# A change to a kernel

A Trainium2 kernel in Tile for eight cores. Each change is traced through the code before it is run; then its result is given, and at the end why.

## The inputs

From the reference program:

~~~python
D_MODEL = 1024
BATCH = 1
SEQ = 512
DEPTH = 1
POOL_WINDOWS = (2, 4, 8, 16)
N_POOL_GROUPS = 4
POOL_WIDTH = D_MODEL // 2
POOL_GROUP = POOL_WIDTH // N_POOL_GROUPS
POOL_OUT_GROUP = D_MODEL // N_POOL_GROUPS
DN_HEADS = 8
DN_HEAD_DIM = 128
DN_WIDTH = DN_HEADS * DN_HEAD_DIM
CONV_K = 4
CHUNK = 64
D_FF = 4 * D_MODEL
PLE_DIM = 256
LN_EPS = 1e-5
RMS_EPS = 1e-6
L2_EPS = 1e-6
DEEPNORM_ALPHA = (2.0 * DEPTH) ** 0.25
DEEPNORM_BETA = (8.0 * DEPTH) ** -0.25
QKV_WIDTH = 3 * DN_WIDTH
IN_WIDTH = POOL_WIDTH + QKV_WIDTH + DN_WIDTH + DN_HEADS + DN_HEADS + 2 * D_MODEL
SPLIT_POINTS = (
    POOL_WIDTH,
    POOL_WIDTH + QKV_WIDTH,
    POOL_WIDTH + QKV_WIDTH + DN_WIDTH,
    POOL_WIDTH + QKV_WIDTH + DN_WIDTH + DN_HEADS,
    POOL_WIDTH + QKV_WIDTH + DN_WIDTH + 2 * DN_HEADS,
    POOL_WIDTH + QKV_WIDTH + DN_WIDTH + 2 * DN_HEADS + D_MODEL,
)
kernel_name = "hybrid_pool_gdn_deepnorm_ple"
_first_inputs = setup_float32
_narrow_inputs = setup_float32
~~~

The reference program's inputs, by name, type and shape, before any split over the cores:

~~~text
x: bfloat16 [1, 512, 1024]
p: bfloat16 [1, 1, 512, 256]
ln_in_g: bfloat16 [1024]
ln_in_b: bfloat16 [1024]
w_in: bfloat16 [1, 1024, 6672]
pool_w: bfloat16 [1, 4, 128, 256]
pool_scale: bfloat16 [1, 1024]
conv_w: bfloat16 [1, 4, 3072]
a_log: bfloat16 [1, 8]
dt_bias: bfloat16 [1, 8]
o_norm_w: bfloat16 [1, 128]
w_out: bfloat16 [1, 1024, 1024]
ln1_g: bfloat16 [1, 1024]
ln1_b: bfloat16 [1, 1024]
w_up: bfloat16 [1, 1024, 4096]
w_down: bfloat16 [1, 4096, 1024]
ple_gate_w: bfloat16 [1, 1024, 1024]
ple_proj_w: bfloat16 [1, 256, 1024]
ln2_g: bfloat16 [1, 1024]
ln2_b: bfloat16 [1, 1024]
~~~

## The kernel

This version passes the check below. Parts that the changes do not touch are left out, as marked.

~~~python
import numpy as np
import ml_dtypes
from concourse import mybir
import concourse.bass as bass
from concourse.libnrt import PhysicalAddress, get_dma_mask_from_physical, logical_to_physical_core_id
BF = mybir.dt.bfloat16
F32 = mybir.dt.float32
I32 = mybir.dt.int32
AF = mybir.ActivationFunctionType
OP = mybir.AluOpType
ALPHA = 2.0 ** 0.25
GROUPS = [list(range(8))]
LEVELS = [1, 2, 4, 8, 16, 32, 64]
def input_shard_spec():
    c8 = ("core_a", "core_b", "hbm")
    return {
        "w_up": (None, None, "hbm"),
        "w_down": (None, "hbm", None),
        "pool_w": (None, ("core_a", "core_b"), None, "hbm"),
        "pool_scale": (None, c8),
        "a_log": (None, c8),
        "dt_bias": (None, c8),
    }
def _tables():
    bf = ml_dtypes.bfloat16
    i = np.arange(128)
    j = i[:, None]
    f = i[None, :]
    ident = (j == f).astype(np.float32)
    neg = np.where(f < j, -1e30, 0.0)
    masks = []
    for b in LEVELS:
        same = (j // (2 * b)) == (f // (2 * b))
        masks.append(np.where(same & (j % (2 * b) < b) & (f % (2 * b) >= b), -1.0, 0.0))
    hi = np.float32(np.asarray(ALPHA, np.float32).astype(bf))
    lo = np.float32(ALPHA) - hi
    cb = np.concatenate([ident, neg] + masks + [ident * hi, ident * lo], axis=1).astype(bf)
    utri = (j <= f).astype(np.float32)
    j2 = np.where(j % 64 == f % 64, 0.5, 0.0).astype(np.float32)
    j4 = np.where(j % 32 == f % 32, 0.25, 0.0).astype(np.float32)
    ft = np.concatenate([utri, j2, j4], axis=1)
    band = []
    for w in (2, 4, 8, 16):
        d = f - j
        first = np.where((d >= 0) & (d < w), 1.0 / np.minimum(f + 1, w), 0.0) - ident
        rest = np.where((d >= 0) & (d < w), 1.0 / w, 0.0) - ident
        d2 = f + 128 - j
        prev = np.where((d2 >= 0) & (d2 < w), 1.0 / w, 0.0)
        band.append(np.concatenate([first, rest, prev], axis=1))
    band = np.stack(band).astype(bf)
    return cb, ft, band
class Plan:
    HOP = 0.17
    def __init__(self, ring):
        self.ops, self.ring, self.tiles = [], ring, {}
    def add(self, eng, dur, fn, deps=(), pr=5, grp=None, at=0.0):
        self.ops.append((eng, dur, fn, tuple(d for d in deps if d is not None), pr, grp, at))
        return len(self.ops) - 1
    def order(self):
        n = len(self.ops)
        end, free = [None] * n, {}
        left = {}
        for o in self.ops:
            if o[5] is not None:
                left[o[5]] = left.get(o[5], 0) + 1
        alloc, released, seq = [], {}, []
        todo = set(range(n))
        while todo:
            cand = []
            for i in todo:
                eng, dur, fn, deps, pr, grp, at = self.ops[i]
                if any(end[d] is None for d in deps):
                    continue
                t = max(free.get(eng, 0.0), at)
                for d in deps:
                    t = max(t, end[d] + (0.0 if self.ops[d][0] == eng == "P" else 0.06 if self.ops[d][0] == eng else self.HOP))
                if grp is not None and grp not in alloc and len(alloc) >= self.ring:
                    old = alloc[len(alloc) - self.ring]
# ... lines 79 to 93 stand in the diff
            if grp is not None:
                if grp not in alloc:
                    alloc.append(grp)
                left[grp] -= 1
                if left[grp] == 0:
                    released[grp] = t + dur
            seq.append((t, len(seq), i))
            todo.discard(i)
        return [i for t, k, i in sorted(seq)]
    def issue(self):
        for i in self.order():
            self.ops[i][2]()
def _phys(logical):
    return logical_to_physical_core_id(logical, 0, trn_type="TRN2")
def kernel(tc, ins, outs):
    nc = tc.nc
    V, A, T, G, S = nc.vector, nc.scalar, nc.tensor, nc.gpsimd, nc.sync
    cb_np, ft_np, band_np = _tables()
    cb_d = nc.inline_tensor(cb_np, "cb_tab")
    ft_d = nc.inline_tensor(ft_np, "ft_tab")
    bd_d = nc.inline_tensor(band_np, "bd_tab")
    NOSYNC = mybir.DependencyInfo(mybir.DependencyClass.NoSync, mybir.DependencyReason.DATA)
    SYNC = mybir.DependencyInfo(mybir.DependencyClass.Sync, mybir.DependencyReason.DATA)
    def after(a, b, info):
        tc.add_manual_dep(a.ins, b.ins.name, info, reason="order")
    state = {"load": None, "ops": []}
    def table(name):
        ins = A.preload_act_table_set(name)
        for o in state["ops"]:
            after(ins, o, NOSYNC)
        state["load"], state["ops"] = ins, []
    def act(out, in_, func, **kw):
        ins = A.activation(out, in_, func, **kw)
        if state["load"] is not None:
            after(ins, state["load"], NOSYNC)
        state["ops"].append(ins)
        return ins
    LNEXP, EXPTANH = "natural_log_exp_and_others", "exp_and_others"
    with tc.sbuf_pool(name="sb", bufs=1) as sb, tc.sbuf_pool(name="wk", bufs=2) as wk, \
            tc.psum_pool(name="pb", bufs=3) as pb, tc.psum_pool(name="pm", bufs=1) as pm, \
            tc.psum_pool(name="pd", bufs=1) as pd:
        smls = pd.tile([128, 512], F32, name="smls")
        bfs = pd.tile([128, 4, 256], BF, name="bfs")
        ring = {"sml": 0, "tiny": 0, "bf": 0}
        def turn(nm, n):
            i = ring[nm]
            ring[nm] = (i + 1) % n
            return i
        def shaped(ap, shape):
            n = int(np.prod(shape[1:]))
            ap = ap[:, 0:n]
            if len(shape) == 3:
                ap = ap.rearrange("p (a b) -> p a b", a=shape[1])
            if len(shape) == 4:
                ap = ap.rearrange("p (a b c) -> p a b c", a=shape[1], b=shape[2])
            return ap
        def big(shape=(128, 512), dt=F32):
            return pb.tile(list(shape), dt, name="big", tag="big")
        def m2t(ph, shape=(128, 512), dt=F32):
            return pm.tile(list(shape), dt, name=f"m2{ph}", tag=f"m2{ph}")
        def sml(shape, dt=F32):
            n = int(np.prod(shape[1:]))
            if n <= 8:
                o = 384 + 8 * turn("tiny", 16)
            else:
                o = 128 * turn("sml", 3)
            return shaped(smls[:, o:o + n], shape)
# ... lines 161 to 169 left out
        A.dma_start(out=cb[:, 0:128], in_=cb_d[:, 0:128])
        prA = sb.tile([16, 128], BF, name="prA")
        A.dma_start(out=prA[0:8, :], in_=ins["ln_in_g"].rearrange("(k p) -> k p", p=128))
        A.dma_start(out=prA[8:16, :], in_=ins["ln_in_b"].rearrange("(k p) -> k p", p=128))
# ... lines 174 to 194 left out
        A.dma_start(out=cb[:, 128:1408], in_=cb_d[:, 128:1408])
# ... lines 196 to 206 left out
        for ph in range(2):
# ... lines 208 to 212 left out
        def stream(dst, src):
# ... lines 214 to 216 left out
            last.append(ins_)
# ... lines 218 to 291 left out
        P = Plan(3)
# ... lines 293 to 304 left out
        def rstd(a, b):
            act(rs[:, a:b], mv[:, a:b, 1], AF.Ln, bias=eps5[:])
            act(rs[:, a:b], rs[:, a:b], AF.Exp, scale=-0.5)
# ... lines 308 to 317 left out
        def plan_turn(t, rd, pr, deps=()):
# ... lines 319 to 326 left out
        def plan_evac(ph, k, deps, pr):
            dst = hT[:, k, ph * 256:(ph + 1) * 256]
            def e0():
# ... lines 330 to 332 left out
                else:
                    A.activation(dst, src, AF.Identity, bias=gbT[:, 8 + k:9 + k], scale=gbT[:, k:k + 1])
# ... lines 335 to 348 left out
        gt = P.add("V", 0.08, lambda: V.tensor_copy(gbT[:], tpa[:]), [tg], 0)
# ... lines 350 to 354 left out
        pt_ = P.add("V", 0.08, lambda: V.tensor_copy(prT[:], fr["tpb"][:]), [tb_], 1)
# ... lines 356 to 368 left out
        t2 = plan_turn(2, rb, 2, ev.values())
        t3 = plan_turn(3, rb, 2, ev.values())
        eb = P.add("V", 0, lambda: None, [t2, t3])
# ... lines 372 to 382 left out
        def kexp():
            fr["ke"] = sb.tile([128, 256], F32, name="ke", tag="junk")
            ke = fr["ke"]
            act(ke[:], bt["kac"][:], AF.Exp, scale=-1.0)
            act(ke[:], ke[:], AF.Ln, bias=one1[:])
            act(ke[:], ke[:], AF.Exp, scale=-1.0)
        kl = P.add("A", 1.1, kexp, [a], 1, "kac")
        ka = P.add("V", 0.34, lambda: V.scalar_tensor_tensor(kT[:, 0:256], fr["ke"][:], 2.0, bt["kac"][:], OP.mult, OP.mult), [kl], 0, "kac")
# ... lines 391 to 407 left out
        def plan_rates(ph, deps, pr, lds=None):
# ... lines 409 to 419 left out
            def r2():
                A.activation(sa[:, ph], sv[:, ph], AF.Abs)
                act(sa[:, ph], sa[:, ph], AF.Exp, scale=-1.0)
                act(sa[:, ph], sa[:, ph], AF.Ln, bias=one1[:])
            a = P.add("A", 0.66, r2, [a], pr)
            ld = P.add("A", 1.28, lambda: table(EXPTANH), [a] + lds, pr) if lds else None
            b = P.add("V", 0.4, lambda: rates2(ph), [a], pr)
            return a, ld, b
        eb_ = []
        def plan_decay(ph, ld, pr):
# ... lines 430 to 435 left out
            a = P.add("V", 0.4, d0, [ld], pr)
# ... lines 437 to 448 left out
            def d3():
                act(ksc[:, :, c2], kin[:, :, c2], AF.Exp)
                for c in range(2):
                    cc = 2 * ph + c
                    act(E[:, cc, :], t["gbm"][:, c, :], AF.Exp, bias=ngc[:, cc:cc + 1])
            e = P.add("A", 0.75, d3, [c_], pr)
            eb_.append(P.add("A", 0.27, lambda: act(ebc[:, ph * 256:ph * 256 + 256], bt[f"gb{ph}"][:], AF.Exp), [b, c_], pr + 2, f"gb{ph}"))
            return e
        tanhs = []
        def half_proj(acc, w, lo, n_, pr, grp, at):
# ... lines 459 to 462 left out
            for h in range(lo, lo + n_, 256):
                for q in range(2):
                    a = P.add("P", 4 * mm(256), lambda h=h, q=q: pj(h, range(4 * q, 4 * q + 4)), [a] + list((ew if h else ev).values()), pr, grp, at=at)
            return a
        def plan_conv(w, n, dst, lo, n_, pr, nm, deps=(), ld=None, at=0.0, dd_=None):
# ... lines 468 to 486 left out
            def th():
                t["th"] = sb.tile([128, n_], BF, name=f"cth{n}", tag=f"xn{n % 2}")
                act(t["th"][:], bank("c")[:], AF.Tanh, scale=0.5)
            a = P.add("A", 0.48 if n_ == 512 else 0.27, th, [a, ld], pr, gc)
            tanhs.append(a)
            return P.add("V", 0.6 if n_ == 512 else 0.34, lambda: V.scalar_tensor_tensor(dst[:, cs], t["th"][:], 1.0, bank("c")[:], OP.add, OP.mult), [a], pr, gc)
        idb = ident.unsqueeze(1).to_broadcast([128, 2, 128])
        dms = {}
        def plan_keys(ph, kd, ed, pr):
            cs = slice(ph * 256, ph * 256 + 256)
            c2 = slice(2 * ph, 2 * ph + 2)
            t = {}
            def s0():
                t["sq"] = wk.tile([128, 256], BF, name="sqk")
                V.tensor_tensor(t["sq"][:], kT[:, cs], kT[:, cs], OP.mult)
            a = P.add("V", 0.2, s0, [kd], pr)
            def s1():
                t["KK"] = [sml([128, 128]) for _ in range(2)]
                for c in range(2):
                    sl = slice((2 * ph + c) * 128, (2 * ph + c + 1) * 128)
                    T.matmul(t["KK"][c], kT[:, sl], kT[:, sl], start=True, stop=True)
            b = P.add("P", 2 * mm(128), s1, [kd], pr)
            def s2():
                t["ssp"] = sml([128, 2])
                for c in range(2):
                    T.matmul(t["ssp"][:, c:c + 1], t["sq"][:, c * 128:(c + 1) * 128], ones[:], start=True, stop=True)
            a = P.add("P", 0.05, s2, [a, b], pr)
            def s3():
                V.tensor_scalar(ss[:, c2], t["ssp"], 4e-6, None, OP.add)
                V.reciprocal(sj[:, c2], ss[:, c2])
                V.tensor_tensor(sj[:, c2], sj[:, c2], ksc[:, 0, c2], OP.mult)
                V.tensor_tensor(kgs[:, c2], ksc[:, 2, c2], sj[:, c2], OP.mult)
            a = P.add("V", 0.55, s3, [a, ed], pr)
            sjd = a
            def s4():
                for c in range(2):
                    cc = 2 * ph + c
                    V.scalar_tensor_tensor(U0[:, cc, :], t["KK"][c], sj[:, cc:cc + 1], E[:, cc, :], OP.mult, OP.mult)
                for n in range(3):
                    V.tensor_tensor(D[:, n, c2, :], U0[:, c2, :], cb[:, (2 + n) * 128:(3 + n) * 128].unsqueeze(1).to_broadcast([128, 2, 128]), OP.mult)
            a = P.add("V", 1.15, s4, [a], pr)
            def s4b(n):
                G.tensor_tensor(D[:, n, c2, :], U0[:, c2, :], cb[:, (2 + n) * 128:(3 + n) * 128].unsqueeze(1).to_broadcast([128, 2, 128]), OP.mult)
            for n in range(3, 7):
                dms[ph, n] = P.add("G", 0.63, lambda n=n: s4b(n), [a], pr)
            def s5():
                inv[ph] = m2t(ph, (128, 2, 2, 128))
                for c in range(2):
                    T.matmul(inv[ph][:, 0, c, :], D[:, 0, 2 * ph + c, :], ident, start=True, stop=True)
            a = P.add("P", 2 * mm(128), s5, [a], pr)
            def s6():
                y0 = wk.tile([128, 2, 2, 128], BF, name=f"yz{ph}")
                V.tensor_tensor(y0[:, 1, :, :], inv[ph][:, 0, :, :], idb, OP.add)
                V.tensor_tensor(y0[:, 0, :, :], D[:, 0, c2, :], idb, OP.add)
                yz[ph] = y0
            return P.add("V", 0.55, s6, [a], pr), sjd
        def plan_level(ph, n, y, z, pr):
            t = {}
            def l0():
                t["o"] = yz[ph]
                for c in range(2):
                    T.matmul(inv[ph][:, 0, c, :], D[:, n, 2 * ph + c, :], t["o"][:, 1, c, :], start=True, stop=True)
            a = P.add("P", 2 * mm(128), l0, [y, dms.get((ph, n))], pr)
            def l1():
                t["P"] = wk.tile([128, 2, 128], BF, name=f"P{ph}")
                V.tensor_tensor(t["P"][:], inv[ph][:, 0, :, :], idb, OP.add)
            a = P.add("V", 0.34, l1, [a], pr)
            def l2():
                if n < 6:
                    for c in range(2):
                        T.matmul(inv[ph][:, 1, c, :], t["o"][:, 0, c, :], t["P"][:, c, :], start=True, stop=True)
                for c in range(2):
                    T.matmul(zt[ph][:, c, :], t["P"][:, c, :], t["o"][:, 0, c, :], start=True, stop=True)
            a = P.add("P", 4 * mm(128), l2, [a, z], pr)
            def l3():
                yz[ph] = wk.tile([128, 2, 2, 128], BF, name=f"yz{ph}")
                if n < 6:
# ... lines 564 to 574 stand in the diff
        Kg = sb.tile([128, 4, 128], BF, name="Kg")
        AT = sb.tile([128, 4, 128], BF, name="AT")
        qg = sb.tile([128, 512], BF, name="qg")
        eq = sb.tile([128, 4], F32, name="eq")
        kgs = sb.tile([128, 4], F32, name="kgs")
        tvs = [None, None]
        def plan_expand(ph, deps, pr):
            t = {}
            def e0():
                t["tk"] = bfr(512 + 256 * ph, [128, 2, 128])
                for c in range(2):
                    T.transpose(t["tk"][:, c, :], kT[:, (2 * ph + c) * 128:(2 * ph + c + 1) * 128], ident)
            a = P.add("P", 2 * mm(128), e0, deps, pr)
# ... lines 588 to 595 stand in the diff
            def q0():
                for c in range(4):
                    sl = slice(c * 128, (c + 1) * 128)
                    T.matmul(tile_of("QK", (128, 4, 128))[:, c, :], kT[:, sl], qT[:, sl], start=True, stop=True)
            b = P.add("P", 4 * mm(128), q0, [a] + deps, pr, "QK")
            def q1():
                t["sqq"] = sb.tile([128, 512], BF, name="sqq", tag="junk")
                A.activation(t["sqq"][:], qT[:], AF.Square)
            c_ = P.add("A", 0.53, q1, [a] + eb_, pr)
            def q2(c):
                V.scalar_tensor_tensor(AT[:, c, :], bt["QK"][:, c, :], sj[:, c:c + 1], E[:, c, :], OP.mult, OP.mult)
            r = [P.add("V", 0.26, lambda c=c: q2(c), [b], pr, "QK") for c in range(4)]
            r.append(P.add("G", 1.1, lambda: G.tensor_tensor(qg[:], qT[:], ebc[:], OP.mult), [a] + eb_, pr))
            def q3():
                t["qs"] = sml([128, 4])
                for c in range(4):
                    T.matmul(t["qs"][:, c:c + 1], t["sqq"][:, c * 128:(c + 1) * 128], ones[:], start=True, stop=True)
            d = P.add("P", 0.08, q3, [c_], pr)
            return r + [P.add("V", 0.07, lambda: V.tensor_scalar(eq[:], t["qs"], 1.28e-4, 5.12e-10, OP.mult, OP.add), [d], pr)]
        Gt = sb.tile([128, 4, 128], BF, name="Gt")
        uu = sb.tile([128, 4, 128], BF, name="uu")
        YA = sb.tile([128, 512], BF, name="YA")
        def plan_gates(c, ld, pr):
            nm = f"g{c}"
            t, a = {}, None
            def g0(ks):
                acc = tile_of(nm, (128, 384))
                for k in ks:
                    T.matmul(acc[:], hT[:, k, c * 128:(c + 1) * 128], w_t[:, k, :, :].rearrange("p a f -> p (a f)"), start=(k == 0), stop=(k == 7))
            for q in range(4):
                a = P.add("P", 2 * mm(384), lambda q=q: g0((2 * q, 2 * q + 1)), [a] + list(ev.values() if c < 2 else list(ew.values()) + tanhs), pr, nm, at=25.9)
            def g1():
                t["th"] = wk.tile([128, 256], BF, name="gth")
                act(t["th"][:], bt[nm][:, 0:256], AF.Tanh, scale=0.5)
            def g1e():
                e = wk.tile([128, 256], F32, name="gte", tag="fa")
                act(e[:], bt[nm][:, 0:256], AF.Exp, scale=-1.0)
                act(e[:], e[:], AF.Ln, bias=one1[:])
                t["th"] = wk.tile([128, 256], BF, name="gth")
                act(t["th"][:], e[:], AF.Exp, scale=-1.0)
            b = P.add("A", 0.27 if c < 2 else 1.1, g1 if c < 2 else g1e, [a, ld], pr, nm)
            if c < 2:
                tanhs.append(b)
            u = P.add("A", 0.16, lambda: A.copy(uu[:, c, :], bt[nm][:, 256:384]), [b], pr, nm)
            def g2():
                zs = wk.tile([128, 128], BF, name="zs")
                s_, o_ = (1.0, OP.add) if c < 2 else (2.0, OP.mult)
                V.scalar_tensor_tensor(zs[:], t["th"][:, 0:128], s_, bt[nm][:, 0:128], o_, OP.mult)
                V.scalar_tensor_tensor(Gt[:, c, :], t["th"][:, 128:256], s_, zs[:], o_, OP.mult)
            return u, P.add("V", 0.41, g2, [b, u], pr, nm)
        def plan_ga(ld, pr):
            b = half_proj(lambda: tile_of("ga", (128, 512)), w_ga, 0, 512, pr, "ga", 27.3)
            def p3():
                tas["ta"] = sb.tile([128, 512], BF, name="ta", tag="xn1")
                act(tas["ta"][:], bt["ga"][:], AF.Tanh, scale=0.5)
            b = P.add("A", 0.48, p3, [b, ld, hd], pr, "ga")
            tanhs.append(b)
            return P.add("G", 0.7, lambda: G.tensor_scalar(tas["ta"][:], tas["ta"][:], 1.0, hw[:, 0:1], OP.add, OP.mult), [b], pr)
        tas = {}
        def plan_pooled(ph, us, gad, pr):
            t = {}
            lo = 256 * ph
            nm = f"dp{ph}"
            def p0():
                dp = tile_of(nm, (128, 256))
                for c in (2 * ph, 2 * ph + 1):
                    sl = slice(c * 128 - lo, c * 128 + 128 - lo)
                    T.matmul(dp[:, sl], uu[:, c, :], band[:, 0:128] if c == 0 else band[:, 128:256], start=True, stop=(c == 0))
# ... lines 664 to 670 left out
            c_ = P.add("P", mm(256), lambda: T.matmul(tile_of(f"ya{ph}", (128, 256))[:], pw[:], t["dd"][:], start=True, stop=True), [a], pr, f"ya{ph}")
            return P.add("V", 0.34, lambda: V.tensor_tensor(YA[:, lo:lo + 256], bt[f"ya{ph}"][:], tas["ta"][:, lo:lo + 256], OP.mult), [c_, gad], pr, f"ya{ph}")
        Vn = sb.tile([128, 4, 128], BF, name="Vn")
        rt = sb.tile([128, 4], F32, name="rt")
        def plan_norms(ph, d):
            c2 = slice(2 * ph, 2 * ph + 2)
            if ph == 0:
                def n0():
                    act(rt[:, c2], ss[:, c2], AF.Ln)
                    act(rt[:, c2], rt[:, c2], AF.Exp, scale=0.5)
                return P.add("A", 0.4, n0, [d], 1)
            def n1():
                rsqrt(rt[:, c2], ss[:, c2], 2, V, "k", G)
                G.tensor_tensor(rt[:, c2], rt[:, c2], ss[:, c2], OP.mult)
            a = P.add("V", 0.2, lambda: None, [d], 4)
            return P.add("G", 2.6, n1, [a], 4)
        def plan_values(rds, ld, pr):
            a = plan_conv(w_v, 2, vT, 0, 512, pr, "v", ew.values(), ld, 21.5, dq)
            t = {}
            def v0():
                t["tv"] = bfr(0, [128, 4, 128])
                for c in range(4):
                    T.transpose(t["tv"][:, c, :], vT[:, c * 128:(c + 1) * 128], ident)
            a = P.add("P", 4 * mm(128), v0, [a], pr)
            def v1(c):
                V.tensor_scalar(Vn[:, c, :], t["tv"][:, c, :], rt[:, c:c + 1], 0.5, OP.mult, OP.mult)
            return [P.add("V", 0.19, lambda c=c: v1(c), [a, rds[c // 2]], pr) for c in range(4)]
        fin = []
        def pool_work():
            local(0)
            local(1)
            for n, nm in enumerate(("g", "b")):
                for h in range(2):
                    G.dma_start(out=ln1[64 * h:64 * h + 64, n, :], in_=ins["ln1_" + nm][0:1, 512 * h:512 * h + 512].to_broadcast([64, 512]))
                for h in range(4):
                    G.dma_start(out=ln2[32 * h:32 * h + 32, n, :], in_=ins["ln2_" + nm][0:1, 256 * h:256 * h + 256].to_broadcast([32, 256]))
            for i in range(2):
                fin.append(sb.tile([128, 8, 256], BF, name=f"fin{i}", tag=f"xf{i}"))
                G.memset(fin[i][:].rearrange("p a f -> p (a f)").bitcast(F32), 0.0)
        hloc = sb.tile([128, 8, 2, 64], BF, name="hloc")
        po = ((pg // 2) * 2 + (1 - pg % 2)) * 32
        PL = [None, None]
        def local(ph):
            G.tensor_copy(hloc[:, :, ph, 0:32], hT[:, :, bass.ds(pg * 32 + 256 * ph, 32)])
            G.tensor_copy(hloc[:, :, ph, 32:64], hT[:, :, bass.ds(po + 256 * ph, 32)])
        def embed():
            ppT = sb.tile([128, 2, 64], BF, name="ppT")
            tpp = sml([128, 2, 64], BF)
            for k in range(2):
                T.transpose(tpp[:, k, :], pp_[:, k * 128:(k + 1) * 128], ident[0:64, 0:64])
            V.tensor_copy(ppT[:], tpp[:])
            for ph in range(2):
                plp = big((128, 256))
                for k in range(2):
                    for q in range(4):
                        T.matmul(plp[32 * q:32 * q + 32, :], ppT[:, k, 32 * ph:32 * ph + 32], wple[:, k, 256 * q:256 * q + 256], start=(k == 0), stop=(k == 1), tile_position=(0, 32 * q))
                PL[ph] = sb.tile([128, 256], F32, name=f"PL{ph}")
                V.tensor_scalar(PL[ph][:], plp[:], 0.5, None, OP.mult)
        mix = [sb.tile([128, 8, 2, 32], BF, name=f"mix{i}") for i in range(2)]
        mT = [sb.tile([128, 8, 64], BF, name=f"mT{i}") for i in range(2)]
        Ws = [None] * 4
        scan = {}
        marks = {}
        sps = {}
        def plan_chunk(c, y0d, wd, sd, dep, ln, pr):
            spd = sps.get(c - 1)
            ph, cl = c // 2, c % 2
            sl = slice(c * 128, (c + 1) * 128)
            t = {}
            St = lambda: scan[c - 1]
            def c00():
                T.matmul(inv[ph][:, 0, 0, :], yz[ph][:, 0, cl, :], Vn[:, c, :], start=True, stop=(c == 0))
            def c0():
                t["y"] = sb.tile([128, 128], BF, name=f"y{c}")
                V.tensor_copy(t["y"][:], inv[ph][:, 0, 0, :])
            a = P.add("P", 0.07, c00, y0d + [spd], pr)
            if c:
                a = P.add("P", 0.08, lambda: T.matmul(inv[ph][:, 0, 0, :], Ws[c], St()[:], start=False, stop=True), [sd, wd, a], pr)
            yd = P.add("V", 0.2, c0, [a], pr)
# ... lines 750 to 756 stand in the diff
                        V.tensor_copy(scan[c][:], inv[ph][:, 1, 0, :])
                    else:
                        V.scalar_tensor_tensor(scan[c][:], St()[:], ksc[:, 3, c:c + 1], inv[ph][:, 1, 0, :], OP.mult, OP.add)
                sd2 = P.add("V", 0.26, c2, [a], pr)
            else:
                sd2 = None
            nm = f"ot{c}"
            def c3():
                if c:
                    T.matmul(tile_of(nm, (128, 128))[:], qg[:, sl], St()[:], start=True, stop=False)
            a = P.add("P", 0.08, c3, [sd, yd, wd] + dep, pr + 1, nm)
            a = P.add("P", 0.08, lambda: T.matmul(tile_of(nm, (128, 128))[:], AT[:, c, :], t["y"][:], start=(c == 0), stop=True), [a, yd], pr + 1, nm)
            def c4():
                so_ = wk.tile([128, 128], BF, name="so")
                t["sm"] = wk.tile([128, 2], F32, name="sm")
                sm = t["sm"]
                A.activation(so_[:], bt[nm][:], AF.Square, accum_out=sm[:, 0:1])
                act(sm[:, 1:2], sm[:, 0:1], AF.Ln, scale=1.0 / 128, bias=eq[:, c:c + 1])
                act(sm[:, 1:2], sm[:, 1:2], AF.Exp, scale=-0.5)
            a = P.add("A", 0.75, c4, [a, ln], pr + 1, nm)
            def c5():
                t["og"] = wk.tile([128, 128], BF, name="og")
                V.scalar_tensor_tensor(t["og"][:], bt[nm][:], t["sm"][:, 1:2], Gt[:, c, :], OP.mult, OP.mult)
            a = P.add("V", 0.26, c5, [a], pr + 1, nm)
            def c6():
                t["tr"] = bfr(512 + 128 * c, [128, 128])
                marks["tr", c] = T.transpose(t["tr"][:], t["og"][:], ident)
            a = P.add("P", 0.08, c6, [a], pr + 1)
            m0 = mix[ph][:, 4 * cl:4 * cl + 4, :, :]
            def c7():
                V.scalar_tensor_tensor(m0[:, :, 0, :], t["tr"][:].rearrange("p (a f) -> p a f", a=4), hq[:], YA[:, sl].rearrange("p (a f) -> p a f", a=4), OP.mult, OP.add)
            a = P.add("V", 0.26, c7, [a], pr + 1)
            def c8():
                m1 = m0.rearrange("p (a e) b f -> p a e b f", e=2)
                for e in range(2):
                    A.copy(m1[:, :, e, 1, :], m1[:, :, 1 - e, 0, :])
            return sd2, P.add("A", 0.3, c8, [a], pr + 1)
        def send_mix(ph):
            with tc.collective(replica_groups=GROUPS, shared_outs=[mT[ph][:]], sems=1, alternate_barrier_sems=True) as cc:
                inc = cc.remote_dma_broadcast_einops(mT[ph][:], mix[ph][:].rearrange("p s a f -> p s (a f)"), remote_sem=cc.sems[0], rearrange="R p S f -> S p R f")
                cc.wait_inc(cc.sems[0], inc, acquire=[mT[ph][:]])
        def plan_scan(ph, zd, sd, dep, kd_, vd, ln, pr):
            cs = (2 * ph, 2 * ph + 1)
            w0 = 1 - ph
            def s1():
                for c in cs[w0:]:
                    T.matmul(tile_of(f"wb{ph}", (128, 2, 128))[:, c % 2, :], Ke[:, c, :], yz[ph][:, 0, c % 2, :], start=True, stop=True)
            a = P.add("P", 0.13, s1, [zd] + kd_, pr, f"wb{ph}")
            def s2():
                W = sb.tile([128, 2, 128], BF, name=f"W{ph}")
                for c in cs[w0:]:
                    Ws[c] = W[:, c % 2, :]
                V.tensor_scalar(W[:, w0:, :], bt[f"wb{ph}"][:, w0:, :], -1.0, None, OP.mult)
            wd = P.add("V", 0.3, s2, [a], pr, f"wb{ph}")
            ms = []
            for c in cs:
                sd, m = plan_chunk(c, [zd] + vd, wd, sd, dep, ln, pr)
                ms.append(m)
            P.add("G", 0.1, lambda: send_mix(ph), ms, pr)
            P.add(f"X{ph}", 3.0, lambda: None, ms, pr)
            return sd, len(P.ops) - 1
        r0a, _, r0 = plan_rates(0, ev.values(), 1)
        e0_ = plan_decay(0, r0, 1)
        y0, s0 = plan_keys(0, ka, e0_, 1)
        nd0 = plan_norms(0, s0)
        r1a, ld, r1 = plan_rates(1, ew.values(), 3, [kl, r0a, rb, nd0])
        kd = plan_conv(w_k, 1, kT, 256, 256, 3, "k", ew.values(), ld)
        e1_ = plan_decay(1, r1, 3)
        y1, s1 = plan_keys(1, kd, e1_, 3)
        za = zb = None
        for n in range(1, 7):
# ... lines 828 to 834 stand in the diff
        def plan_norm(src, deps, J, n, gb, dst, tag, pr, ln=None):
            t = {}
            w = n / 512
            def a0():
                st = wk.tile([128, 6], F32, name=f"st{tag}")
                t["mv"] = wk.tile([128, 2], F32, name=f"mv{tag}")
                V.bn_stats(st[:], src())
                V.bn_aggr(t["mv"][:], st[:])
                V.scalar_tensor_tensor(t["mv"][:, 1:2], t["mv"][:, 0:1], t["mv"][:, 0:1], t["mv"][:, 1:2], OP.mult, OP.add)
            a = P.add("V", 0.6 * w + 0.5, a0, deps, pr)
            def a1():
                t["mp"] = sml([128, 2])
                T.matmul(t["mp"], J, t["mv"][:], start=True, stop=True)
            a = P.add("P", 0.12, a1, [a], pr)
            def a2():
                t["mu"] = wk.tile([128, 2], F32, name=f"mu{tag}")
                V.tensor_copy(t["mu"][:], t["mp"])
                t["nv"] = wk.tile([128, 2], F32, name=f"nv{tag}")
                V.scalar_tensor_tensor(t["nv"][:, 0:1], t["mu"][:, 0:1], t["mu"][:, 0:1], t["mu"][:, 1:2], OP.mult, OP.subtract)
            a = P.add("V", 0.33, a2, [a], pr)
            def a3():
                act(t["nv"][:, 1:2], t["nv"][:, 0:1], AF.Ln, scale=-1.0, bias=eps5[:])
                act(t["nv"][:, 1:2], t["nv"][:, 1:2], AF.Exp, scale=-0.5)
            b = P.add("A", 0.45, a3, [a, ln], pr)
            def a4():
                t["t"] = wk.tile([128, n], F32, name=f"t{tag}", tag="fb" if n == 256 else "t1")
                V.scalar_tensor_tensor(t["t"][:], src(), t["mu"][:, 0:1], gb[:, 0, :], OP.subtract, OP.mult)
            a = P.add("V", 0.2 + 0.46 * w, a4, [a], pr)
            return b, P.add("V", 0.2 + 0.46 * w, lambda: V.scalar_tensor_tensor(dst(), t["t"][:], t["nv"][:, 1:2], gb[:, 1, :], OP.mult, OP.add), [a, b], pr)
        accs = {}
        def plan_out(ph, sc, net, pr):
            def r0(h):
                if h == 0:
                    accs["o", ph] = m2t(ph)
                acc = accs["o", ph]
                for k in range(4):
                    for i in range(2):
                        T.matmul(acc[64 * h:64 * h + 64, 128 * k:128 * k + 128], hloc[:, 4 * h + k, ph, :], aI[i], start=(k == 0 and i == 0), stop=False, tile_position=(0, 64 * h))
            a = P.add("P", 0.9, lambda: (r0(0), r0(1)), [sc, pool_], pr)
            def o0(ks):
                for k in ks:
                    for h in range(2):
                        T.matmul(accs["o", ph][64 * h:64 * h + 64, :], mT[ph][:, k, :], wout[:, k, 512 * h:512 * h + 512], start=False, stop=(k == 7), tile_position=(0, 64 * h))
            for q in range(4):
                a = P.add("P", 0.53, lambda q=q: o0((2 * q, 2 * q + 1)), [a, net], pr)
            t = {}
            def dst():
                t["h1"] = wk.tile([128, 512], BF, name="h1")
                return t["h1"][:]
            lnd, a = plan_norm(lambda: accs["o", ph][:], [a], J2, 512, ln1, dst, "1", pr)
            def n1():
                t["tp"] = bfr(512 * ph, (128, 4, 2, 64))
                for j in range(4):
                    T.transpose(t["tp"][:, j, :, :].rearrange("p a f -> p (a f)"), t["h1"][:, 128 * j:128 * j + 128], ident)
                ht = sb.tile([128, 2, 4, 64], BF, name=f"h1T{ph}")
                t["ht"] = ht
                h1T[ph] = ht[:].rearrange("p h j t -> p (h j) t")
            a = P.add("P", 0.27, n1, [a], pr)
            src = lambda: t["tp"][:].rearrange("p j h t -> p h j t")
            a = P.add("A", 0.27, lambda: A.copy(t["ht"][:, 0, :, :], src()[:, 0, :, :]), [a], pr)
            b = P.add("V", 0.2, lambda: V.tensor_copy(t["ht"][:, 1, :, :], src()[:, 1, :, :]), [a], pr)
            return lnd, b
        hid = {}
        def plan_up(ph, deps, pr):
            r = []
            for q in range(2):
                nm = f"up{ph}{q}"
                a = None
# ... lines 903 to 916 left out
                r.append(P.add("V", 0.34, lambda t=t, q=q: V.tensor_tensor(hid[ph][:, 8 * q:8 * q + 8, :], t["rl"][:], t["rl"][:], OP.mult), [a], pr))
# ... lines 918 to 938 left out
            net = P.add(f"Y{ph}", 1.7, lambda: None, [x], 3)
            a = P.add("P", 0.3, own0, [a, h1d], pr + 1)
            for k in range(8):
                a = P.add("P", 0.27, lambda k=k: d0(0, (2 * k, 2 * k + 1)), [a], pr + 1)
            return a, net
        def arms():
            for arm in tc.SwitchCoreId([mybir.EngineType.Pool], n=128):
                base = arm.logical - arm.logical % 8
                yield arm, arm.logical % 8, [_phys(base + r) for r in range(8)]
        def to_partner(ph):
            with tc.collective(replica_groups=GROUPS, shared_outs=[xr[ph][:]], sems=1, alternate_barrier_sems=True) as cc:
                for arm, rk, ph_ in arms():
                    d = ph_[rk ^ 1]
                    mask = get_dma_mask_from_physical(ph_[rk], d)
                    pa = PhysicalAddress.from_phys(d)
                    back = get_dma_mask_from_physical(d, ph_[rk])
                    cc.remote_dma(xr[ph][:], xo[ph][:], remote_sem=cc.sems[0], pid=pa.pnc, routing_id=pa.rid, dma_engine_mask=mask)
                    cc.wait_inc(cc.sems[0], bin(back).count("1"), acquire=[xr[ph][:]])
        yo = [sb.tile([128, 256], BF, name=f"yo{i}") for i in range(2)]
        def plan_gate(ph, own, net, pre, pr):
            t = {}
            def g0():
                t["r"] = wk.tile([128, 256], BF, name="r")
                V.tensor_tensor(t["r"][:], accs["d", ph][:], xr[ph][:], OP.add)
            a = P.add("V", 0.34, g0, [own, net], pr)
            def g1():
                t["tp"] = bfr(256 * ph, (128, 2, 4, 32))
                for j in range(2):
                    T.transpose(t["tp"][:, j, :, :].rearrange("p a f -> p (a f)"), t["r"][:, 128 * j:128 * j + 128], ident)
                t["rT"] = wk.tile([128, 2, 4, 32], BF, name="rT")
            a = P.add("P", 0.13, g1, [a, emb], pr)
            b = P.add("A", 0.16, lambda: A.copy(t["rT"][:, 0, :, :], t["tp"][:, 0, :, :]), [a], pr)
            c_ = P.add("V", 0.13, lambda: V.tensor_copy(t["rT"][:, 1, :, :], t["tp"][:, 1, :, :]), [b], pr)
            def g2(ks):
                for k in ks:
                    for q in range(4):
                        T.matmul(tile_of(f"gg{ph}", (128, 256))[32 * q:32 * q + 32, :], t["rT"][:, k % 2, k // 2, :], wg[0][:, k, 256 * q:256 * q + 256], start=(k == 0), stop=(k == 7), tile_position=(0, 32 * q))
            a = None
            for k in range(4):
                a = P.add("P", 0.29, lambda k=k: g2((2 * k, 2 * k + 1)), [a, b, c_, wgd], pr, f"gg{ph}", at=WG[2 * k + 1])
            l1 = P.add("A", 1.28, lambda: table(EXPTANH), pre, pr)
            def g3():
                t["th"] = wk.tile([128, 256], BF, name="th")
                act(t["th"][:], bt[f"gg{ph}"][:], AF.Tanh, scale=0.5)
            a = P.add("A", 0.27, g3, [a, l1], pr, f"gg{ph}")
            l2 = P.add("A", 1.28, lambda: table(LNEXP), [a], pr)
            def g4():
                t["z"] = wk.tile([128, 256], F32, name="z", tag="fa")
                V.scalar_tensor_tensor(t["z"][:], t["th"][:], 1.0, PL[ph][:], OP.add, OP.mult)
                V.tensor_tensor(t["z"][:], t["z"][:], t["r"][:], OP.add)
            a = P.add("V", 0.82, g4, [a, emb], pr)
            lnd, a = plan_norm(lambda: t["z"][:], [a], J4, 256, ln2, lambda: yo[ph][:], "2", pr, l2)
            P.add("G", 0.1, lambda: to_first(ph), [a, pool_], pr)
            return lnd
        def to_first(ph):
            f_ = fin[ph]
            with tc.collective(replica_groups=GROUPS, shared_outs=[f_[:]], sems=1, alternate_barrier_sems=True) as cc:
                for arm, rk, ph_ in arms():
                    masks = [get_dma_mask_from_physical(p, ph_[0]) for p in ph_]
                    pa = PhysicalAddress.from_phys(ph_[0])
                    cc.remote_dma(f_[:, rk, :], yo[ph][:], remote_sem=cc.sems[0], pid=pa.pnc, routing_id=pa.rid, dma_engine_mask=masks[rk])
                    if rk == 0:
                        cc.wait_inc(cc.sems[0], sum(bin(m).count("1") for m in masks), acquire=[f_[:]])
            dst = outs[0][0, 256 * ph:256 * ph + 256, :].rearrange("(r t) (q c) -> q t r c", t=32, q=4)
            for q in range(4):
                S.dma_start(out=dst[q], in_=f_[32 * q:32 * q + 32, :, :])
        for i in range(60):
# ... lines 1006 to 1012 stand in the diff
        gd += [plan_gates(c, ln, 6) for c in (2, 3)]
        ydb = plan_pooled(1, [u for u, _ in gd[1:]], gad, 6)
        _, net1 = plan_scan(1, zb, sd, qd + [d for _, d in gd] + [ydb, hd], xd, vd, ln, 3)
        wg = []
        def stream_gate():
            wg.append(sb.tile([128, 8, 1024], BF, name="wg", tag="wf"))
            for k in range(8):
                stream(wg[0][:, k, :], rows("ple_gate_w")[:, k, :])
        wgd = P.add("X9", 0.0, stream_gate, [d for _, d in gd] + qd + vd + [gad, kd, ka], 0)
        def embed():
            t = {}
            def b0():
                t["ppT"] = sb.tile([128, 2, 64], BF, name="ppT")
                t["tpp"] = bfr(256, [128, 2, 64])
                for k in range(2):
                    T.transpose(t["tpp"][:, k, :], pp_[:, k * 128:(k + 1) * 128], ident[0:64, 0:64])
            a = P.add("P", 0.12, b0, [h0], 8, at=53.0)
            a = P.add("V", 0.13, lambda: V.tensor_copy(t["ppT"][:], t["tpp"]), [a], 8)
            r = []
            for ph in range(2):
                def b1(ph=ph):
                    for k in range(2):
                        for q in range(4):
                            T.matmul(tile_of(f"pl{ph}", (128, 256))[32 * q:32 * q + 32, :], t["ppT"][:, k, 32 * ph:32 * ph + 32], wple[:, k, 256 * q:256 * q + 256], start=(k == 0), stop=(k == 1), tile_position=(0, 32 * q))
                b = P.add("P", 0.3, b1, [a], 8, f"pl{ph}")
                def b2(ph=ph):
                    PL[ph] = sb.tile([128, 256], F32, name=f"PL{ph}")
                    V.tensor_scalar(PL[ph][:], bt[f"pl{ph}"][:], 0.5, None, OP.mult)
                r.append(P.add("V", 0.34, b2, [b], 8, f"pl{ph}"))
            return r[1]
        lna, h0 = plan_out(0, net0, net0, 3)
        emb = embed()
        lnb_, h1_ = plan_out(1, net1, net1, 4)
        u0, u1 = plan_up(0, [h0, zb, pool_], 6), plan_up(1, [h1_, zb], 7)
        o0, x0 = plan_down(0, h0, u0, 8)
        l0 = plan_gate(0, o0, x0, [lna, lnb_], 2)
        o1, x1 = plan_down(1, h1_, u1, 10)
        plan_gate(1, o1, x1, [l0], 2)
        with tc.manual_schedule(engines={mybir.EngineType.DVE, mybir.EngineType.Activation, mybir.EngineType.PE}):
            P.issue()
~~~

## The check

Each version is built for the chip and then run in the instruction-level simulator with its race detector on. The run must end, and the outputs must be finite and agree with the reference within bounds. A version can fail by a data race, a semaphore race, a deadlock, NaN or inf, wrong values, a read of memory that it has not written, or a refusal by the build. The simulator fills memory that was never written with NaN and refuses most reads of bytes that still belong to an earlier tile. Tile gives a tile its slot at its first write; tiles of one tag take their slots in the order in which the code first writes them, while other ready work may be reordered; a deadlock over slots is found when the kernel is built.

## Change 1, to the kernel above

~~~diff
--- before.py
+++ after.py
@@ -79,15 +79,19 @@
                     if old not in released:
                         continue
                     t = max(t, released[old] + self.HOP)
-                cand.append((t, pr, i))
+                cand.append((t, pr - 0.6 if grp in alloc else pr, i))
             best = None
             for t, pr, i in sorted(cand):
                 eng, dur = self.ops[i][0], self.ops[i][1]
-                if any(p2 < pr and self.ops[j][0] == eng and t2 < t + 0.6 * dur for t2, p2, j in cand):
+                if any(p2 < pr and self.ops[j][0] == eng and t2 < t + 0.7 * dur for t2, p2, j in cand):
                     continue
                 best = (t, i)
                 break
             t, i = best
+            if self.ops[i][4] == 99 and t > self.ops[i][6] + 4:
+                end[i] = t
+                todo.discard(i)
+                continue
             eng, dur, fn, deps, pr, grp, at = self.ops[i]
             end[i] = t + dur
             free[eng] = t + dur
@@ -564,11 +568,11 @@
                     A.copy(yz[ph][:, 1, :, :], inv[ph][:, 1, :, :])
             y = P.add("A", 0.27 if n < 6 else 0.0, l3, [a], pr)
             def l4():
-                if ph == 0 or n % 2:
+                if n % 2 != ph:
                     A.copy(yz[ph][:, 0, :, :], zt[ph])
                 else:
                     V.tensor_copy(yz[ph][:, 0, :, :], zt[ph])
-            z = P.add("A" if ph == 0 or n % 2 else "V", 0.27, l4, [a, y], pr)
+            z = P.add("A" if n % 2 != ph else "V", 0.3, l4, [a, y], pr)
             return y, z
         zt = [b_[:, 0:256].rearrange("p (c f) -> p c f", c=2) for b_ in (zbank, smls)]
         Ke = sb.tile([128, 4, 128], BF, name="Ke")
@@ -588,8 +592,11 @@
             def e1(c):
                 cc = 2 * ph + c
                 A.activation(Ke[:, cc, :], t["tk"][:, c, :], AF.Copy, scale=ksc[:, 1, cc:cc + 1])
-                A.activation(Kg[:, cc, :], t["tk"][:, c, :], AF.Copy, scale=kgs[:, cc:cc + 1])
-            return [P.add("A", 0.5, lambda c=c: e1(c), [a], pr) for c in range(2)]
+            def e2(c):
+                cc = 2 * ph + c
+                V.tensor_scalar(Kg[:, cc, :], t["tk"][:, c, :], kgs[:, cc:cc + 1], None, OP.mult)
+            r = [P.add("A", 0.25, lambda c=c: e1(c), [a], pr) for c in range(2)]
+            return r + [P.add("V", 0.19, lambda c=c: e2(c), [a] + r, pr) for c in range(2)]
         def plan_queries(deps, ld, pr):
             a = plan_conv(w_q, 0, qT, 0, 512, pr, "q", ew.values(), ld, 20.0, dq)
             t = {}
@@ -750,7 +757,7 @@
             if c < 3:
                 def c1():
                     T.matmul(inv[ph][:, 1, 0, :], Kg[:, c, :], t["y"][:], start=True, stop=True)
-                a = sps[c] = P.add("P", 0.08, c1, [yd], pr)
+                a = sps[c] = P.add("P", 0.08, c1, [yd, wd], pr)
                 def c2():
                     scan[c] = sb.tile([128, 128], BF, name=f"S{c}")
                     if c == 0:
@@ -828,7 +835,7 @@
             y0, za = plan_level(0, n, y0, za, 1)
             y1, zb = plan_level(1, n, y1, zb, 2)
         nd1 = plan_norms(1, s1)
-        xd = plan_expand(0, [s0], 5) + plan_expand(1, [s1], 5)
+        xd = plan_expand(0, [s0], 6) + plan_expand(1, [s1], 7)
         qd = plan_queries([s0, s1, kd, ka], ld, 5)
         vd = plan_values([nd0, nd1], ld, 4)
         h1T = [None, None]
@@ -1006,7 +1013,7 @@
             P.add("P", mm(256), keep, [za], 99, at=46.0 + 0.2 * i)
         pool_ = P.add("G", 5.0, pool_work, [s1, nd1], 9)
         gd = [plan_gates(c, ld, 5) for c in range(2)]
-        gad = plan_ga(ld, 5)
+        gad = plan_ga(ld, 4.5)
         yda = plan_pooled(0, [u for u, _ in gd], gad, 5)
         ln = P.add("A", 1.28, lambda: table(LNEXP), tanhs, 0)
         sd, net0 = plan_scan(0, za, None, qd + [d for _, d in gd] + [yda, hd], xd, vd, ln, 3)
~~~

### Trace

1. Diff, in order.
 - `order()`: ops of an already allocated group rank 0.6 better; the hold-back factor goes from 0.6 to 0.7 of a duration; an op of priority 99 whose start exceeds `at + 4` is dropped.
 - `plan_level.l4`: the z copy goes to ScalarE when `n % 2 != ph`, else VectorE. It touches `zt[ph]` (zbank or `smls[:, 0:256]`) and `yz[ph][:, 0]`.
 - `plan_expand`: Kg moves from ScalarE to a VectorE `tensor_scalar`, reading `tk` in `bfs` and `kgs`.
 - `plan_chunk`: `c1` gains dependency `wd`.
 - `plan_expand` priorities become 6 and 7; `plan_ga` becomes 4.5, affecting group "ga" and tag `xn1`.

2. Can the planner end with no choice, so that `t, i = best` fails? The op with the lowest adjusted priority can never be skipped, because the skip needs `p2 < pr`. So `best` is set whenever `cand` is nonempty. `pr - 0.6 if grp in alloc else pr` parses as one conditional, and `None` never enters `alloc`, since the append sits under `if grp is not None`.

3. Can `cand` be empty because the ring of 3 is full of groups that wait on an unallocated one? Group "ga" waits for `ld` and `hd` before tanh; "g0" and "g1" wait for `ld`; the convolutions of `plan_conv` wait for `ld`. `ld` waits on `kl, r0a, rb, nd0`, and `nd0` on `s0`, hence on the first decay. The printed `at` values (20.0, 21.5, 25.9, 27.3) hold the projections back, the first-half chain has priority 1, and favouring open groups drains the ring sooner. The late groups do not wait on each other: `c3` needs `qd`, `gd` and `yda`, so those groups' work precedes "ot0", and `ln` then needs only finished tanhs. The exact times rest on omitted durations; the printed edges show no cycle.

4. Does dropping a `keep` op break the bookkeeping? In the printed loop, thresholds run from 50.0 (i = 0) through 56.0 (i = 30) to 61.8 (i = 59). The drop sets `end[i]` and discards i, touching neither `free` nor `left`. The op was added as `P.add("P", mm(256), keep, [za], 99, at=...)`, with no group, so no release count is lost. The return value is not kept in the printed line, so no printed op depends on it. The body of `keep` is omitted.

5. Does `l4` still order z correctly? Trips: ph 0 runs n = 1 on A, n = 2 on V, n = 6 on V; ph 1 runs n = 1 on V, n = 2 on A, n = 6 on A. The planner label uses the same test as the body, so labelled engine and issued engine agree. `[a, y]` puts `l4` after the matmuls into `zt` and after `l3`, which creates the new `yz[ph]`. At n = 6 `l3` only creates the tile and `l4` makes its first write. The next `l0` depends on y and reads half 1; `l2` depends on z as well and reads half 0, so neither reads before its writer. VectorE and ScalarE may both read fp32 PSUM and write bf16 SBUF.

6. Can the moved reader of `zt[1]` meet another engine in the `smls` bank? The Trainium skill's PSUM page warns that two engines in one bank and quadrant collide even on different addresses. `smls` is one tile, tracked by bank, so the semaphores cover V, A and PE accesses. Is data at columns 0–255 overwritten first? `KK` is the printed user of the 128-wide slots, and phase 1's KK is consumed by `s4` before `y1`, hence before its levels. Later visible calls are `[128, 2]` and `[128, 4]`, which go to columns 384–511. The matmuls there are single start/stop groups, so cleared written-bits harm no open sum.

7. Is the new Kg operation legal and fed? `V.tensor_scalar(Kg[:, cc, :], t["tk"][:, c, :], kgs[:, cc:cc + 1], None, OP.mult)` has one bf16 PSUM input, an fp32 `[128, 1]` SBUF scalar and bf16 SBUF output, which VectorE may do. `kgs` is written by `s3`; `plan_keys` returns that op as `sjd`, which is `s0` or `s1`, and `plan_expand` takes it as dependency. The same-engine hazard between `s3` and `e2` is a recorded dependency, so it gets its wait.

8. Does `tk` survive until the later VectorE read? It occupies 512–767 (ph 0) and 768–1023 (ph 1). `tv` occupies 0–511. `c6` writes `tr` at 512, 640, 768 and 896. `e2` is in the returned list, so it is in `xd`; `xd` feeds `s1` of the scan, then `wd`; `c3`, the ancestor of `c6`, needs `wd`. All four Kg copies, both phases, are issued before the first `tr`.

9. Is Kg written before `c1` reads it? For c = 0 the chain to `yd` was `y0d + [spd]`, with no `xd`. The added `wd` covers this: `wd` follows `s1`, which needs every element of `xd`. For c = 1 and c = 2 the accumulating matmul already needs `wd`. c = 3 has no `c1`.

10. Does delaying `c1` let it clear an open accumulation in `inv[ph]`? `c00` of chunk 1 opens a sum in the same bank, and `c1` has `start=True`. `c00` of c = 1 depends on `sps[0]`, so `c1` of chunk 0 precedes it; c = 3 likewise depends on `sps[2]`. c = 2 lies in the other bank. `c1` of chunk 1 follows `yd`, by which time its sum has been read. The region that `c2` of chunk 0 reads is overwritten only after `sd2`, through `sd`.

11. Could the earlier "ga" take the single `xn1` slot before the second key half's `cth1`, so that `cth1` waits for pooling, which waits on `ln`, which waits on `cth1`'s tanh? That would be a cycle. The key half has priority 3 and `at=0`; "ga" starts at 27.3 with 4.5, or 3.9 once open, and its tanh also needs `hd`. The key tanh stays ahead on ScalarE whenever both are ready. This closes by priority and start time rather than by an explicit edge, so some risk remains.

12. Weighing: the riskiest new access is `e2`'s read of `tk` and write of Kg on VectorE. `P.add("P", 0.08, c1, [yd, wd], pr)` together with `return r + [...]` closes it. The re-ranked plan leaves a small risk of a slot or ring deadlock. The forecast is that the version passes.

Verdict before the run: it passes the check (chance of passing: 75 in 100).

### Result

The version passed the check.

## Why change 1 passed

A near version read memory that it had not written, or went out of bounds:

~~~text
concourse.bass_interp.WorkerFailure: Worker process crashed during simulation: 1 (exit code 1), 2 (exit code 1), 3 (exit code 1), 4 (exit code 1), 5 (exit code 1), 6 (exit code 1), 7 (exit code 1), 8 (exit code 1)
Worker 1 raised RuntimeError: Attempt to read data for sbuf tensor Kg_249 (id: 65) accessed memory that's uninitialized
(The other workers' errors are in this exception's `raised`, and on stderr.)
~~~

From that version to this one:

~~~diff
--- before.py
+++ after.py
@@ -758,5 +758,5 @@
                 def c1():
                     T.matmul(inv[ph][:, 1, 0, :], Kg[:, c, :], t["y"][:], start=True, stop=True)
-                a = sps[c] = P.add("P", 0.08, c1, [yd], pr)
+                a = sps[c] = P.add("P", 0.08, c1, [yd, wd], pr)
                 def c2():
                     scan[c] = sb.tile([128, 128], BF, name=f"S{c}")
~~~

The place most easily broken is chunk 0's read of `Kg`. The change moves that write from `e1` on ScalarE to `e2` on VectorE, behind `[a] + r`, and lowers it from priority 5 to 6 and 7. `c1` of chunk 0 runs `T.matmul(inv[ph][:, 1, 0, :], Kg[:, c, :], ...)`. With `[yd]` alone its ancestors are `y0d + [spd]`, that is `[zd] + vd` with no predecessor: nothing from `xd`. `order()` then has no edge forcing `e2` first, and a reader issued before its writer has no write to wait for.

The near version has exactly that `[yd]` and stops on uninitialized `Kg_249`. The message names no instruction pair; by elimination the reader is `c1` of chunk 0, because `c1` holds the only printed read of `Kg`, chunks 1 and 2 already get `wd` through `[sd, wd, a]`, and chunk 3 has no `c1`.

`[yd, wd]` closes it: `wd` follows `s1`, whose deps hold `kd_`, which is all of `xd`, so all four `Kg` copies are issued earlier. The deciding rule comes from the code: a dependency must be listed in the plan for `order()` to guarantee it; otherwise only the planned times may hold the order.

The passing kernel before the change also had `[yd]`. No printed edge protected it; likely the planned times did, with `Kg` written right after `Ke` at priority 5.

On a chip. No chip run of this version is shown, and a pass in the simulator leaves that open.

The trace in hindsight. Step 9 decided it: chunk 0 reached `c1` without `xd`, and `wd` supplies it; the near run confirms this.

One false aside, in step 6: "Later visible calls are `[128, 2]` and `[128, 4]`". The first `embed` also holds `sml([128, 2, 64], BF)`, a 128-wide slot. It is replaced by the second `embed` before the printed `emb = embed()`, so the conclusion stands.

Step 3's "The late groups do not wait on each other" is too wide: the multiply in group "ya0" has deps `[c_, gad]`, so "ya0" stays open until `gad` comes out of group "ga". Step 3 rested on omitted durations and step 11 on priorities and times, with `hd` left out. The pass settles both doubts for this schedule: no ring or `xn1` deadlock arose. Step 4 did not see the body of `keep`.

To carry over. When a write in a hand-planned schedule moves to another engine or gets a later priority, check for each reader, first loop trip included, that the reader's listed dependencies reach the new writer; planned times alone may have held the old order.
